# A change to a kernel

A Trainium2 kernel in Tile. Each change is traced through the code before it is run; then its result is given, and at the end why.

## The inputs

From the reference program:

~~~python
D_MODEL = 2048
BATCH = 1
SEQ = 512
DEPTH = 1
DEC_BATCH = 8
DEC_SEQ = 1
PAST_LEN = 4096
PAGE_SIZE = 128
MIX_WIDTH = D_MODEL
DN_WIDTH = MIX_WIDTH // 2
DN_HEADS = 8
DN_HEAD_DIM = DN_WIDTH // DN_HEADS
CONV_W = 4
CHUNK = 64
POOL_WIDTH = MIX_WIDTH - DN_WIDTH
POOL_WINDOWS = (2, 4, 8, 16)
N_POOL_GROUPS = len(POOL_WINDOWS)
POOL_GROUP = POOL_WIDTH // N_POOL_GROUPS
POOL_BUF = max(POOL_WINDOWS) - 1
D_FF = -(-8 * D_MODEL // (3 * 256)) * 256
IN_COLS = 4 * DN_WIDTH + 2 * DN_HEADS + POOL_WIDTH
EPS = 1e-6
kernel_name = "hymba_gdn_pool_decoder_step"
_drawn_inputs = setup_inputs
def setup_inputs(seed: int = 0) -> dict:
    key = jax.random.key(seed)
    ks = jax.random.split(key, 20)
    f32 = jnp.float32
    def nrm(k, shape, scale):
        return jax.random.normal(k, shape, f32) * scale
    x_prompt = nrm(ks[0], (BATCH, SEQ, D_MODEL), 1.0)
    x_sample = nrm(ks[1], (DEC_BATCH, DEC_SEQ, D_MODEL), 1.0)
    state_delta = nrm(ks[2], (DEPTH, DEC_BATCH, DN_HEADS, DN_HEAD_DIM, DN_HEAD_DIM), DN_HEAD_DIM ** -0.5)
    state_conv = nrm(ks[3], (DEPTH, DEC_BATCH, CONV_W - 1, 3 * DN_WIDTH), 1.0)
    state_pool = nrm(ks[4], (DEPTH, DEC_BATCH, POOL_BUF, POOL_WIDTH), 1.0)
    norm_mix = 1.0 + nrm(ks[5], (DEPTH, D_MODEL), 0.02)
    w_in = nrm(ks[6], (DEPTH, D_MODEL, IN_COLS), D_MODEL ** -0.5)
    conv_w = nrm(ks[7], (DEPTH, CONV_W, 3 * DN_WIDTH), CONV_W ** -0.5)
    a_log = jnp.log(jax.random.uniform(ks[8], (DEPTH, DN_HEADS), f32, 1.0, 16.0))
    dt = jnp.exp(jax.random.uniform(ks[9], (DEPTH, DN_HEADS), f32, math.log(1e-3), math.log(1e-1)))
    dt_bias = dt + jnp.log(-jnp.expm1(-dt))
    dn_norm = 1.0 + nrm(ks[10], (DEPTH, DN_HEAD_DIM), 0.02)
    w_pool = nrm(ks[11], (DEPTH, N_POOL_GROUPS, POOL_GROUP, POOL_GROUP), POOL_GROUP ** -0.5)
    pool_scale = 1.0 + nrm(ks[12], (DEPTH, POOL_WIDTH), 0.1)
    w_out = nrm(ks[13], (DEPTH, MIX_WIDTH, D_MODEL), (2 * DEPTH * MIX_WIDTH) ** -0.5)
    norm_ffn = 1.0 + nrm(ks[14], (DEPTH, D_MODEL), 0.02)
    w_gate_up = nrm(ks[15], (DEPTH, D_MODEL, 2 * D_FF), D_MODEL ** -0.5)
    w_down = nrm(ks[16], (DEPTH, D_FF, D_MODEL), (2 * DEPTH * D_FF) ** -0.5)
    norm_final = 1.0 + nrm(ks[17], (D_MODEL,), 0.02)
    return {"x_prompt": x_prompt, "x_sample": x_sample,
            "state_delta": state_delta, "state_conv": state_conv, "state_pool": state_pool,
            "norm_mix": norm_mix, "w_in": w_in, "conv_w": conv_w, "a_log": a_log,
            "dt_bias": dt_bias, "dn_norm": dn_norm, "w_pool": w_pool, "pool_scale": pool_scale,
            "w_out": w_out, "norm_ffn": norm_ffn, "w_gate_up": w_gate_up, "w_down": w_down,
            "norm_final": norm_final}
def setup_inputs(seed=0):
    import zlib
    import numpy as np
    out = dict(_drawn_inputs(seed))
    spreads = {}
    factors = {'dn_norm': 8.0, 'norm_ffn': 5.457, 'norm_final': 2.816}
    for name, (base, spread) in spreads.items():
        noise = np.random.default_rng([zlib.crc32(name.encode()), seed]).standard_normal(out[name].shape)
        drawn = base * np.exp(spread * noise) if base else spread * noise
        out[name] = __import__('jax').numpy.asarray(drawn.astype(out[name].dtype))
    for name, factor in factors.items():
        out[name] = (out[name] * factor).astype(out[name].dtype)
    return out
~~~

## The kernel

This version passes the check below. Parts that the changes do not touch are left out, as marked.

~~~python
from contextlib import ExitStack
import concourse.bass as bass
import concourse.tile as tile
from concourse import mybir
from concourse._compat import with_exitstack
from concourse.masks import make_identity
F32 = mybir.dt.float32
F32R = mybir.dt.float32r
I32 = mybir.dt.int32
AF = mybir.ActivationFunctionType
ALU = mybir.AluOpType
AX = mybir.AxisListType
PSUM = bass.MemoryType.PSUM
DRAM = bass.MemoryType.DRAM
P = 128
D = 2048
KT = D // P
NB = 8
SEQ = 512
NTOK = NB + SEQ
H = 8
NCH = 4
FF = 5632
# ... lines 24 to 30 stand in the diff
SIZES = (7, 7, 8)
HG = 8
BUFS = {
    "ext": 2, "y": 1, "ys": 1, "g3": 3, "junk": 1, "ss": 2, "rr": 2, "nb": 1, "u": 1, "tm": 2, "xt_": 1, "uu": 2,
    "qts": 1, "fq": 2, "aq": 1, "vs": 1, "R": 2, "W": 2, "S": 2, "so": 2, "ro": 2, "s0": 2, "s2": 1, "kd": 4, "st": 2,
}
SKEW = 3
AHEAD = 2000
class Weave:
    def __init__(self):
        self.tracks, self.wait, self.now, self.single, self.feed = ([], []), [0, 0], 0, [], None
    def add(self, task, track=0, delay=0):
        self.tracks[track].append((task, self.now + delay))
    def at(self, step, task):
        self.single.append([step, task])
    def step(self):
        self.now += 1
        if self.feed:
            self.feed(self.now)
        for x in list(self.single):
            if self.now >= x[0]:
                n = next(x[1], None)
                if n is None:
                    self.single.remove(x)
                else:
                    x[0] = self.now + n
        for i, tasks in enumerate(self.tracks):
            self.wait[i] -= 1
            while tasks and self.wait[i] <= 0 and self.now >= tasks[0][1]:
                n = next(tasks[0][0], None)
                if n is None:
                    tasks.pop(0)
# ... lines 63 to 68 left out
def decoder_kernel(ctx, tc, x_prompt, x_sample, state_delta, state_conv, state_pool, norm_mix, w_in,
# ... lines 70 to 73 left out
    te, act, dve, pool, sp = nc.tensor, nc.scalar, nc.vector, nc.gpsimd, nc.sync
    const = ctx.enter_context(tc.tile_pool(name="const", bufs=1))
    dram = ctx.enter_context(tc.tile_pool(name="dram", bufs=1, space=DRAM))
    ps_mm = ctx.enter_context(tc.tile_pool(name="ps_mm", bufs=3, space=PSUM))
    ps_dn = ctx.enter_context(tc.tile_pool(name="ps_dn", bufs=5, space=PSUM))
    wpl = ctx.enter_context(tc.tile_pool(name="wpl", bufs=3))
    xs_ = ExitStack()
    xpl = xs_.enter_context(tc.tile_pool(name="xpl", bufs=1))
    mpl = ctx.enter_context(tc.tile_pool(name="mpl", bufs=1, side="right"))
# ... lines 83 to 102 left out
    xh = xpl.tile([P, KT, NTOK], F32R, name="xh")
    xl = xpl.tile([P, KT, NTOK], F32R, name="xl")
    mixa = mpl.tile([P, 8, NTOK], F32, name="mixa")
    mixb = mpl.tile([P, 8, NTOK], F32, name="mixb")
    mix = [mixa[:, k, :] for k in range(8)] + [mixb[:, k, :] for k in range(8)]
    xhk = [xh[:, k, :] for k in range(KT)]
    xlk = [xl[:, k, :] for k in range(KT)]
    xs_d = dram.tile([KT, P, NTOK], F32, name="xs_d")
    h_d = dram.tile([KT, P, NTOK], F32, name="h_d")
    a_d = dram.tile([FP, P, 8, HALF], F32, name="a_d")
    weave = Weave()
    def granule(view, k0, n, mcols, parts=None):
        raw = wpl.tile([P, HG * P], F32, tag="raw", name="raw")
        hi = wpl.tile([P, HG * P], F32R, tag="hi", name="hi")
        lo = wpl.tile([P, HG * P], F32R, tag="lo", name="lo")
        f = n * mcols
        def load(ks=slice(0, n)):
            sp.dma_start(raw[:, :f].rearrange("p (k c) -> p k c", k=n)[:, ks, :], view[:, k0 + ks.start:k0 + ks.stop, :])
        def cut(eng, r=slice(0, f)):
            if eng is act:
                act.copy(hi[:, r], raw[:, r])
            else:
                dve.tensor_tensor(lo[:, r], raw[:, r], hi[:, r].bitcast(F32), op=ALU.subtract)
        if parts is None:
            with tc.high_priority(offset=AHEAD):
                load()
                cut(act)
                cut(dve)
        else:
            parts.append((load, cut))
        return (hi[:, :f].rearrange("p (k c) -> p k c", k=n),
                lo[:, :f].rearrange("p (k c) -> p k c", k=n))
    def weights(view, K, parts=None):
        ng = -(-K // HG)
# ... lines 137 to 139 left out
        for n in sizes:
            hi, lo = granule(view, k0, n, P, parts)
            for j in range(n):
                out.append((hi[:, j, :], lo[:, j, :]))
# ... lines 144 to 147 left out
    def step(acc, w, hi, lo, ci, i, i0=0):
# ... lines 149 to 154 left out
    def product(w, hi, lo, evict, skew=SKEW, i0=0):
# ... lines 156 to 160 left out
        for i in range(K + skew):
# ... lines 162 to 165 left out
            if i >= skew:
                step(acc, w, hi, lo, 1, i - skew, i0)
                if i < K + skew - 1:
                    weave.step()
        finish(1)
        weave.step()
    def split(hi, lo, src):
        act.copy(hi, src)
        dve.tensor_tensor(lo, src, hi.bitcast(F32), op=ALU.subtract)
    def part(hk, half, k0=0, k1=8):
        return (mixa, mixb)[hk][:, k0:k1, HALF * half:HALF * half + HALF]
    def subtract(dst, a, b):
        n = dst.shape[1]
        for r in (slice(0, n // 2), slice(n // 2, n)):
            dve.tensor_tensor(dst[:, r, :], a[:, r, :], b[:, r, :], op=ALU.subtract)
    def mixed(k0, k1):
        b11, t1, b21, b22 = (part(hk, half, k0, k1) for hk in range(2) for half in range(2))
        subtract(b22, b22, t1)
        subtract(b21, b21, b22)
        return lambda: subtract(t1, b22, b11)
# ... lines 186 to 214 left out
    rb = pre.tile([P, NTOK], F32, name="rb")
    def normed_out(out, acc, c0, c1, base):
        dve.tensor_tensor(out, acc[:, c0 - base:c1 - base], rb[:out.shape[0], c0:c1], op=ALU.mult)
    def stacked(name, bufs=1, side="left"):
        stack = ExitStack()
        return stack, stack.enter_context(tc.tile_pool(name=name, bufs=bufs, side=side, reuse_waits="tile"))
    def form_tiles(pool_, name):
        return tuple(pool_.tile([P, 8, HALF], F32R, name=name + x) for x in "hl")
# ... lines 223 to 228 left out
    fb = mixb.rearrange("p k c -> p (k c)")
    quarters = mixa[:, 0:4, :].rearrange("p k c -> p (k c)").rearrange("p (q c) -> p q c", q=8)
    rows = [mix[m] for m in (4, 5, 10, 11, 12, 13, 14, 15)]
    def load_raw(src, t=None):
        if t is None:
            t = wpl.tile([P, HG * P], F32, tag="raw", name="raw")
        t = t[:, :src.shape[1] * P]
        sp.dma_start(t.rearrange("p (k c) -> p k c", c=P), src)
        return t
    def cut_raw(raw, pool_=wpl):
        n = raw.shape[1]
        hi = pool_.tile([P, HG * P], F32R, tag="hi", name="hi")[:, :n]
        lo = pool_.tile([P, HG * P], F32R, tag="lo", name="lo")[:, :n]
        act.copy(hi, raw)
        dve.tensor_tensor(lo, raw, hi.bitcast(F32), op=ALU.subtract)
        return [x.rearrange("p (k c) -> p k c", c=P) for x in (hi, lo)]
# ... lines 245 to 250 left out
    class Pair:
        def __init__(self, view, out):
            self.view, self.out, self.raw, self.w, self.bank, self.between = view, out, {}, {}, {}, {}
        def load(self, name, t=None):
            self.raw[name] = load_raw(self.view(int(name[1]) - 1, int(name[2]) - 1), t)
        def cut(self, name, pool_=wpl):
            self.w[name] = cut_raw(self.raw[name], pool_)
        def add(self, name):
            r = self.raw
            a, b, dst, op = {"S3": ("A11", "A21", "A21", ALU.subtract), "S2": ("A22", "S3", "A22", ALU.subtract),
                             "S1": ("S2", "A11", "A11", ALU.add), "S4": ("A12", "S2", "A12", ALU.subtract)}[name]
            r[name] = r[dst]
            dve.tensor_tensor(r[name], r[a], r[b], op=op)
        def multiply(self, n):
# ... lines 265 to 267 left out
            for k, task in self.between.get(n, ()):
                if k > k0:
                    passes(self.bank[n], self.w[w], form, stop=False, ks=range(k0, k))
                task()
# ... lines 272 to 275 left out
        def combine(self, n):
            m1, u2, u3 = (cm[:, q, :] for q in range(3))
            b = self.bank
            if n == "M1":
                act.copy(m1, b[n])
# ... lines 281 to 291 left out
        def plain(self, hook):
# ... lines 293 to 297 left out
            for i in range(2):
                act.copy(cm[:, i, :], a[i])
# ... lines 300 to 315 left out
    class LastPair(Pair):
# ... lines 317 to 321 left out
        def add(self, name):
            r = self.raw
            a, b, dst, op = {"S3": ("A11", "A21", "A21", ALU.subtract), "S2": ("A22", "S3", "S3", ALU.subtract),
                             "S1": ("S2", "A11", "A11", ALU.add), "S4": ("A12", "S2", "S2", ALU.subtract)}[name]
            r[name] = r[dst]
            dve.tensor_tensor(r[name], r[a], r[b], op=op)
        def combine(self, n):
# ... lines 329 to 332 left out
            if n == "M1":
                act.copy(m1, p)
# ... lines 335 to 357 left out
    def strassen(pairs, r21, hook, extra, order=FIRST):
# ... lines 359 to 361 left out
        for i, (q, n) in enumerate(steps):
            j = i % 7
            hook(q, j)
            if q + 1 < len(pairs):
                swap = q + 2 == len(pairs) and order is FIRST
                name = {0: "A21", 2: "A11", 3: "A12" if swap else "A22", 4: "A22" if swap else "A12"}.get(j)
                if name:
                    pairs[q + 1].load(name, r21 if name == "A21" else None)
            (p, name), (p4, name4) = block(i + 3), block(i + 4)
            pool_ = extra if i % 4 == 0 else wpl
# ... lines 372 to 382 left out
    c_d = dram.tile([24, P, SEQ], F32, name="c_d")
# ... lines 384 to 386 left out
    gcr_d = dram.tile([H, SEQ], F32, name="gcr_d")
    def columns():
        return pre.tile([P, NTOK], F32, tag="ext", name="ext", bufs=2)
    def stored(o, t):
        pool.tensor_copy(ccs[:, :, t], o[:, 0:NB])
        pool.tensor_copy(ccp[:, :, t], o[:, NTOK - 3:NTOK])
# ... lines 393 to 407 stand in the diff
        if ci:
            stored(o, t)
    def in_cols(t):
        return t * P if t < 32 else 4112 + (t - 32) * P
    class InPair(Pair):
        def __init__(self, t0):
# ... lines 414 to 428 left out
    with tc.tile_pool(name="ph0", bufs=2) as ph0, tc.high_priority(offset=10 * AHEAD), tc.manual_schedule():
# ... lines 430 to 439 left out
        def square_sums(ti, eng, cols=slice(0, D), j=0):
            src, out = xts[ti][:, cols], ss0[:, 2 * ti + j:2 * ti + j + 1]
            sq = ph0.tile([P, D // 2], mybir.dt.bfloat16, name=f"sq{j}", bufs=1)[:, :src.shape[1]]
            if eng is act:
# ... lines 444 to 461 left out
        class Block:
            def __init__(self, ci, j):
                self.ci, self.k = ci, 2 * j
                self.cols = slice(NB + 256 * ci, NB + 256 * ci + 256)
                self.raw = (mixa, mixb)[j // 4][:, self.k % 8:self.k % 8 + 2, self.cols]
# ... lines 467 to 476 left out
            def fetch(self, eng):
                pt = self.pt.rearrange("p (k c) -> p k c", k=2)
                if eng is act:
                    act.copy(self.raw, pt)
                else:
                    dve.tensor_copy(self.raw, pt)
            def high(self):
                for kk in range(2):
                    act.activation(self.hi[:, kk, :], self.raw[:, kk, :], AF.Copy, scale=nmix(self.k + kk))
            def low(self):
                for kk in range(2):
                    dve.scalar_tensor_tensor(self.lo[:, kk, :], self.raw[:, kk, :], nmix(self.k + kk),
                                             self.hi[:, kk, :].bitcast(F32), op0=ALU.mult, op1=ALU.subtract)
        def load_x(ti):
            sp.dma_start(xts[ti], x_prompt[0][P * (ti - 1):P * ti, :])
# ... lines 492 to 494 left out
        raw3 = wpl.tile([P, HG * P], F32, tag="raw", name="raw")
        hi3, lo3 = (ph0.tile([P, HG * P], F32R, name=f"{x}3", bufs=1) for x in ("hi", "lo"))
        w_second += [tuple(x[:, k * P:(k + 1) * P] for x in (hi3, lo3)) for k in range(HG)]
# ... lines 498 to 502 left out
        parts[0][0](slice(2, HG))
# ... lines 504 to 507 left out
        sp.dma_start(raw3.rearrange("p (k c) -> p k c", k=HG), win_view(1024 + P)[:, HG:2 * HG, :])
        sp.dma_start(wba_raw, w_in[0].rearrange("(k p) c -> p k c", p=P)[:, :, 4096:4112])
        sp.dma_start(pr1[96:112, :], norm_ffn[0].rearrange("(t p) -> t p", p=P))
        sp.dma_start(pr1[0:96, :], conv_w[0].rearrange("i (t p) -> (i t) p", p=P))
        sp.dma_start(pr2[0:16, :], norm_final.rearrange("(t p) -> t p", p=P))
        sp.dma_start(pr2[16:24, :], pool_scale[0].rearrange("(t p) -> t p", p=P))
        sp.dma_start(pr2[24:25, :], dn_norm[0:1, :])
        sp.dma_start(adt[:, 0:H], a_log[0:1, :].broadcast_to([P, H]))
        sp.dma_start(adt[:, H:2 * H], dt_bias[0:1, :].broadcast_to([P, H]))
# ... lines 517 to 521 left out
        for x in ("A11", "A21", "A12"):
            plain_pairs[0].load(x)
# ... lines 524 to 535 left out
        def spill(kg):
            m, r = (mixa, mixb)[kg // 2], slice(4 * (kg % 2), 4 * (kg % 2) + 4)
# ... lines 538 to 546 left out
        for h in range(2):
            act.copy((mixa, mixb)[h][:, :, 0:NB],
# ... lines 549 to 551 left out
        for h in range(2):
            r = slice(8 * h, 8 * h + 8)
            dve.tensor_tensor(xms[:, r, :], (mixa, mixb)[h][:, :, 0:NB],
                              prm[:, 96 + 8 * h:104 + 8 * h].rearrange("p (k o) -> p k o", o=1)
                              .broadcast_to([P, 8, NB]), op=ALU.mult)
        act.copy(xh[:, :, 0:NB], xms)
        sb = ph0.tile([P, P], F32, name="sb", bufs=1)
        dve.tensor_scalar(sb, ones, ss0[:, 0:1], None, op0=ALU.mult)
        dve.tensor_tensor(xl[:, :, 0:NB], xms, xh[:, :, 0:NB].bitcast(F32), op=ALU.subtract)
# ... lines 561 to 569 left out
        parts[0][1](act, slice(2 * P, HG * P))
        B[0].low()
        for i in range(17):
# ... lines 573 to 576 left out
            if i == 9:
                act.copy(hi3, raw3)
# ... lines 579 to 584 left out
            if i == 0:
                parts[0][1](dve, slice(2 * P, HG * P))
# ... lines 587 to 603 left out
            if i == 9:
                dve.tensor_tensor(lo3, raw3, hi3.bitcast(F32), op=ALU.subtract)
# ... lines 606 to 654 left out
    with tc.high_priority(offset=9 * AHEAD), tc.manual_schedule():
# ... lines 656 to 662 left out
        r21a, r21b = (xap.tile([P, HG * P], F32, tag=x, name="r21" + x) for x in ("hi", "lo"))
        raw = {"T1": part(0, 1), "T2": part(1, 1), "T3": part(0, 0), "T4": part(1, 0)}
        def make(name, k):
            r = slice(k, k + 2)
            if name == "T3":
                dve.tensor_tensor(raw["T3"][:, r, :], raw["T2"][:, r, :], raw["T3"][:, r, :], op=ALU.subtract)
                return
            less, n0 = {"T1": ("T3", 0), "T2": ("T1", 8), "T4": ("T2", 8)}[name]
            for kk in (k, k + 1):
                dve.scalar_tensor_tensor(raw[name][:, kk, :], raw[name][:, kk, :], nmix(n0 + kk), raw[less][:, kk, :],
                                         op0=ALU.mult, op1=ALU.subtract)
        def split_form(name, k):
            hi, lo = (x[:, k:k + 2, :] for x in forms[name])
            act.copy(hi, raw[name][:, k:k + 2, :])
            dve.tensor_tensor(lo, raw[name][:, k:k + 2, :], hi.bitcast(F32), op=ALU.subtract)
# ... lines 678 to 683 left out
        bas = xap.tile([P, HG * P], F32, tag="lo", name="bas")[:32, 0:NTOK]
        def row(k, a, b):
            return mixa[:, k, HALF + a:HALF + b]
# ... lines 687 to 693 left out
        gr = mixa[:H, 2:4, HALF:HALF + 256]
# ... lines 695 to 783 left out
        plain_pairs[0].load("A22")
        for k in range(8):
            act.activation(raw["T3"][:, k, :], raw["T3"][:, k, :], AF.Copy, scale=nmix(k))
        form("T1")
        logits_out(1)
        def to_plain(step):
            gates(step)
            p = plain_pairs[1]
            if step == 0:
                p.load("A11")
                p.load("A21", r21a)
                p.load("A12")
                for k in range(0, 8, 2):
                    make("T2", k)
            elif step == 1:
                p.load("A22")
# ... lines 800 to 803 left out
        def to_strassen(step):
            gates(5 + step)
            p = pairs[0]
            if step == 0:
                p.load("A11")
                p.load("A22")
                p.load("A21", r21b)
                form("T4")
            elif step == 1:
                p.load("A12")
# ... lines 814 to 820 left out
                p.cut("S3")
                p.add("S2")
        plain_pairs[0].plain(to_plain)
        plain_pairs[1].plain(to_strassen)
        b_order = [t for h in range(H) for t in (h, 16 + h, *{6: (28, 29), 7: (30, 31)}.get(h, ()))] + [36, 37, 38, 39]
        b_raw, b_cut = {}, {}
        def feed_load(n):
# ... lines 828 to 839 stand in the diff
        nparts = []
        w_next = weights(win_view(0), KT, nparts)
# ... lines 842 to 847 stand in the diff
                pool.dma_start(b12, xs_d[0:8].rearrange("k p c -> p k c")[:, :, HALF:])
            if j == 2:
                nparts[1][0]()
            if j == 3:
                nparts[0][0]()
            if j == 6:
                hi, lo = forms["T1"]
# ... lines 855 to 858 left out
                for k in range(8):
                    dve.scalar_tensor_tensor(lo[:, k, :], b12[:, k, :], nmix(k), hi[:, k, :].bitcast(F32),
                                             op0=ALU.mult, op1=ALU.subtract)
        strassen(pairs, fb[:, 0:HG * P], after, xap)
# ... lines 863 to 868 left out
    with ExitStack() as p1:
        gt = p1.enter_context(tc.tile_pool(name="gt", bufs=1))
        d1 = p1.enter_context(tc.tile_pool(name="d1", bufs=1))
        def d1tile(tag, shape, name, dtype=F32):
            return (pre if tag == "ext" else d1).tile(shape, dtype, tag=tag, name=name, bufs=BUFS[tag])
        def scratch(*tags):
            width = {"nb": 1024, "u": 1024}
            tiles = [[d1tile(t, [P, width.get(t, SEQ)], "sc_" + t), 0] for t in tags]
# ... lines 877 to 890 left out
        def load_rows(rows, tags):
            out = []
            r0 = 0
            for tag in tags:
                n = min(rows.shape[0] - r0, SEQ)
                if n < P:
                    nt = d1tile(tag, [P, P], "nt")
                    pool.dma_start(nt[:n, :], rows[r0:r0 + n, :])
                    out.append((r0, [nt[:n, :]]))
                else:
# ... lines 901 to 903 left out
                    out.append((r0, [nt[:, j, :] for j in range(n // P)]))
# ... lines 905 to 916 left out
        def states():
# ... lines 918 to 951 left out
            sp.dma_start(nc_sample[0, :, 0:2, :], state_conv[0, :, 1:3, :])
            sp.dma_start(np_sample[0, :, 0:14, :], state_pool[0, :, 1:15, :])
        utfs = []
        for i in range(2):
            ut = gt.tile([P, 2, NCH, P], F32, name=f"utf{i}")
            pool.memset(ut, 0.0)
            utfs.append(ut)
# ... lines 959 to 961 left out
        kept_d = dram.tile([4, 3, P, SEQ], F32, name="kept_d")
# ... lines 963 to 967 left out
        def ck(c):
            return slice(P * c, P * (c + 1))
        traced = set()
        def qkv_tile(t, w, i0=0):
            o = columns()
            product(w, xhk, xlk, lambda ci, c0, c1, acc: to_columns(o, t, ci, acc), i0=i0)
# ... lines 974 to 985 stand in the diff
                sp.dma_start(x, kept_d[h - 4, i])
        def load_u(h):
            utf = utfs[h % 2].rearrange("p a c j -> p (a c) j")
            for q in range(4):
                r = slice(32 * q, 32 * q + 32)
                sp.dma_start(utf[r, :, r], ud_d[h, q].rearrange("a c s j -> s (a c) j"))
        def load_decay(h):
            gcbs[h] = d1tile("g3", [P, SEQ], "gcb")
            sp.dma_start(gcbs[h], gcr_d[h:h + 1, :].broadcast_to([P, SEQ]))
        def decay(h):
            gcb = gcbs.pop(h)
            dm = d1tile("g3", [P, SEQ], "dm")
            for c in range(NCH):
                dve.scalar_tensor_tensor(dm[:, ck(c)], gcb[:, ck(c)], gcs[:, c, h:h + 1], mneg,
                                         op0=ALU.subtract, op1=ALU.min)
            return gcb, dm
        def squares(src, ss):
            junk = d1tile("junk", [P, P], "junk")
            for c in range(NCH):
# ... lines 1005 to 1016 stand in the diff
            conv[4]()
            yield 1
            _, dm = decay(h)
            yield 1
            conv[5]()
            act.activation(dm, dm, AF.Exp)
# ... lines 1023 to 1037 left out
            kd = kds[h] = d1tile("kd" if h < 4 else "qts", [P, SEQ], "kd")
# ... lines 1039 to 1043 left out
            for c in range(NCH):
                if c == 2:
                    yield 1
                dve.scalar_tensor_tensor(nn[:, ck(c)], gp_[:, ck(c)], fk[:, c:c + 1], dm[:, ck(c)],
# ... lines 1048 to 1050 left out
            nn3 = v3(nn)
            for q in range(4):
                r = slice(32 * q, 32 * q + 32)
                sp.dma_start(nd_d[h, q].rearrange("c s j -> s c j"), nn3[r, :, r])
# ... lines 1055 to 1058 left out
            if not nbs:
                nbs.append(d1tile("nb", [P, 32, 32], "nb"))
            sp.dma_start(nbs[0][16 * h:16 * h + 16].rearrange("p s j -> p (s j)"),
# ... lines 1062 to 1065 left out
            if h >= 4:
                yield 1
                pool.dma_start(kept_d[h - 4, 1], nn)
        def eliminate():
# ... lines 1070 to 1074 left out
            yield 6
            work = 0.0
            for t in range(31, 0, -1):
                w = 32 - t
                tm = d1tile("tm", [P, 256], "tm")
                tv = tm[:, 0:t * w].rearrange("p (s j) -> p s j", j=w)
                dve.tensor_tensor(tv, nb[:, 0:t, t:t + 1].broadcast_to([P, t, w]),
# ... lines 1082 to 1090 stand in the diff
            for hs in (slice(0, 1), slice(1, H)):
                for a, x in enumerate((uf, utr)):
                    sp.dma_start(ud_d[hs, :, a].rearrange("h q c s j -> (h q) c (s j)"),
                                 x[16 * hs.start:16 * hs.stop])
            yield 4
            load_u(0)
            yield 4
            load_u(1)
        def first_qv():
            for f in take_qv(0):
                f()
                yield 1
        def take_qv(h):
            x = [d1tile("s0", [P, 528], "qT")[:, 13:528]]
            q = convolution(x[0], h, y_tile)
            v = []
# ... lines 1107 to 1115 stand in the diff
            if h + 1 < H:
                assert 17 + h in traced
                to_come = take_qv(h + 1)
                to_come.pop(0)()
                del to_come[1:3]
            else:
                to_come = []
            def more():
                if to_come:
                    to_come.pop(0)()
# ... lines 1126 to 1131 left out
            for c in range(NCH):
                te.matmul(xp[:, P * c:P * c + 96], nn[:, ck(c)], tdf[:, c, 0:96], start=True, stop=True)
            xt_ = d1tile("xt_", [P, NCH, 96], "xt_")
            act.copy(xt_, v3(xp)[:, :, 0:96])
            act.activation(dm, dm, AF.Exp)
            cur = d1tile("uu", [P, SEQ], "uu")
# ... lines 1138 to 1141 left out
            qts = d1tile("qts", [P, SEQ], "qts")
# ... lines 1143 to 1147 left out
            for it in range(3):
# ... lines 1149 to 1155 left out
                if it == 0:
# ... lines 1157 to 1161 left out
                    aq = d1tile("aq", [P, SEQ], "aq")
# ... lines 1163 to 1165 left out
                if it == 1:
# ... lines 1167 to 1169 left out
                    vs = d1tile("vs", [P, SEQ], "vs")
                    dve.tensor_tensor(v3(vs), v3(vtp), bc3(ik), op=ALU.mult)
# ... lines 1172 to 1178 left out
            for c in range(NCH):
                if S is None:
                    R = vs[:, ck(c)]
                else:
# ... lines 1183 to 1185 left out
                    with tc.high_priority(offset=AHEAD):
                        dve.scalar_tensor_tensor(R, kp[:, 0:P], negc[:, c, h:h + 1], vs[:, ck(c)],
# ... lines 1188 to 1193 left out
                with tc.high_priority(offset=AHEAD):
                    act.copy(W, wp[:, 0:P])
# ... lines 1196 to 1213 left out
            assert not to_come
            weave.at(weave.now + 1, gate(h, op_, fq, nn))
            if h + 2 < H:
                load_u(h + 2)
            if h == H - 1:
                for task in (conv_out(), sample_norms(), *map(sample_product, range(H)), sample_out()):
                    weave.add(task, 0, max(0, SPLIT + 1 - weave.now))
            sp.dma_start(nd_prompt[0, 0, h], S)
        def gate(h, op_, fq, on):
# ... lines 1223 to 1240 left out
            dve.scalar_tensor_tensor(mix[h][:, NB:NTOK], otp, dnw, mix[h][:, NB:NTOK], op0=ALU.mult, op1=ALU.mult)
# ... lines 1242 to 1244 left out
        def sample_norms():
            take = scratch("aq", "vs", "qts")
# ... lines 1247 to 1271 left out
        def sample_product(h):
            pk = pst()
            for hf in range(2):
                s0 = d1tile("uu", [P, 4, P], "s0")
                sp.dma_start(s0, state_delta[0, 4 * hf:4 * hf + 4, h].rearrange("b k v -> k b v"))
# ... lines 1277 to 1282 left out
        def sample_out():
# ... lines 1284 to 1293 left out
            dve.tensor_tensor(us, vv, ks, op=ALU.subtract)
# ... lines 1295 to 1307 left out
            dve.scalar_tensor_tensor(mixa[:, :, 0:NB], ro.rearrange("p (h b) -> p h b", h=H), dnw, mixa[:, :, 0:NB],
# ... lines 1309 to 1313 left out
            sp.dma_start(u_d, ur)
            yield 1
        def conv_out():
# ... lines 1317 to 1329 left out
            sp.dma_start(nc_prompt[0, 0].rearrange("j (t p) -> (j t) p", p=P), st[:72, :])
# ... lines 1331 to 1337 left out
        def pool_tile(t, operands, w=None):
# ... lines 1339 to 1341 left out
            pe0 = d1tile("s0", [P, 528], "pe0")
            pool.memset(pe0[:, 0:15], 0.0)
            def evict(ci, c0, c1, acc):
# ... lines 1345 to 1347 left out
                else:
                    normed_out(pe0[:, 15 + 256:15 + 512], acc, 264, NTOK, 264)
            product(w, xhk, xlk, evict)
            for _ in pooled(t, pe0, operands):
                if weave.now <= SPLIT:
                    pass
        def pooled(t, pe0, operands):
# ... lines 1355 to 1357 left out
            cur = pe0
            d = 1
            while d < win:
                lo = 15 - (win - 2 * d)
                nxt = d1tile("g3", [P, 528], "pes")
                dve.tensor_tensor(nxt[:, lo:527], cur[:, lo:527], cur[:, lo - d:527 - d], op=ALU.add)
# ... lines 1364 to 1370 stand in the diff
            dve.scalar_tensor_tensor(pw[:, 0:NB], pw[:, 0:NB], 1.0 / win, pcs[:, :, t],
                                     op0=ALU.mult, op1=ALU.subtract)
            hi, lo = operands(t)
            split(hi, lo, pw)
            yield
        def pool_mix(gi, dh, dl):
            hi, lo = granule(wpv[:, gi], 0, 2, 256)
# ... lines 1378 to 1388 left out
        def pool_out():
# ... lines 1390 to 1400 left out
            sp.dma_start(np_prompt[0, 0].rearrange("j (t p) -> (j t) p", p=P), st[:120, :])
        SPLIT = 16 * 23
        splits = {}
        def operands(t):
            gi = t // 2
            if gi not in splits:
                tags = ("ext", "ext") if gi % 2 == 0 else ("nb", "u")
                tags = {2: ("ext", "ext"), 3: ("nb", "u"), 1: ("ext", "ext"), 0: ("nb", "u")}[gi]
                dh = [d1tile(x, [P, NTOK], "dh", F32R) for x in tags]
                dl = [d1tile("kd", [P, NTOK], "dl", F32R) for _ in range(2)]
                splits[gi] = dh, dl
            return splits[gi][0][t % 2], splits[gi][1][t % 2]
        def weights_of(i):
            return b_cut.pop(2 * i) + b_cut.pop(2 * i + 1)
        def pool_tiles(ts, i=None):
            for t in ts:
                pool_tile(t, operands, weights_of(i) if i else None)
                i = i and i + 1
                if t % 2:
                    weave.add(pool_mix(t // 2, *splits[t // 2]), 1, 18 if t == 5 else 12 if t > 1 else 7)
        with tc.high_priority(offset=8 * AHEAD), tc.manual_schedule():
            weave.feed = feed
# ... lines 1423 to 1432 stand in the diff
                load_decay(0)
                yield 8
                for h in range(H):
                    yield from delta(h)
            weave.at(D0 - 8, deltas())
            for i, t in enumerate(b_order[:20]):
                w = weights_of(i) if i else w_next
                if t >= 24:
                    z_tile(t - 24, w)
                else:
# ... lines 1443 to 1448 stand in the diff
        weave.add(pool_mix(3, *splits[3]), 1, 12)
        pool_tiles((2, 3, 0, 1))
        weave.add(pool_out(), 0, 6)
        order = [*range(8), 14, 15, 12, 13, 10, 11, 8, 9]
        subtract(part(0, 1), part(0, 1), part(0, 0))
        for k in order[:14]:
# ... lines 1455 to 1465 left out
        for i in range(KT + SKEW):
            if i == 14:
                weave.finish(1)
# ... lines 1469 to 1474 left out
            weave.step()
# ... lines 1476 to 1483 left out
    sqa = p2a.tile([P, NTOK], F32, name="sqa")
    rb2 = p2a.tile([P, NTOK], F32, name="rb2")
# ... lines 1486 to 1504 left out
    def to_dram(fp):
        q = quarters
        pool.tensor_tensor(q[:, 4:8:2, :], q[:, 1:4:2, :], q[:, 0:2, :], op=ALU.subtract)
        pool.tensor_tensor(q[:, 5, :], q[:, 3, :], q[:, 4, :], op=ALU.subtract)
        pool.tensor_tensor(q[:, 7, :], q[:, 2, :], q[:, 5, :], op=ALU.subtract)
# ... lines 1510 to 1513 left out
        s0 = ssp.tile([P, 4, P], F32, tag="s0", name="s0")
# ... lines 1515 to 1523 left out
        pool.tensor_tensor(s0, s0, eg, op=ALU.mult)
        pool.tensor_tensor(ub, ub, s0, op=ALU.add)
# ... lines 1526 to 1544 left out
    def spread(half, dg):
        pb = pst()[:, :HALF]
        te.matmul(pb, ones, dg, start=True, stop=True)
        act.copy(rb2[:, HALF * half:HALF * half + HALF], pb)
# ... lines 1549 to 1552 left out
    def normed(hk, half, k0, k1, eng=dve):
        x, rb = part(hk, half, k0, k1), rb2[:, HALF * half:HALF * half + HALF]
        eng.tensor_tensor(x, x, rb.rearrange("p (o c) -> p o c", o=1).broadcast_to([P, k1 - k0, HALF]), op=ALU.mult)
    def mix_t1(k0, k1, eng=dve):
        x = part(0, 0, k0, k1)
        eng.tensor_tensor(x, part(0, 1, k0, k1), x, op=ALU.subtract)
    def cut_form(name, src, k0=0, k1=8):
        hi, lo = forms[name]
        cuts = [slice(k, k + 2) for k in range(k0, k1, 2)]
        for r in cuts:
            act.copy(hi[:, r, :], src[:, r, :])
        for r in cuts:
            dve.tensor_tensor(lo[:, r, :], src[:, r, :], hi[:, r, :].bitcast(F32), op=ALU.subtract)
    clock, ready, weigh = [0], [], []
    def out_pair(m0):
        def out(i, half, a, b):
# ... lines 1569 to 1571 left out
            if half:
                ready.append((m0 + i, clock[0]))
        return Pair(lambda i, j: wov[:, 8 * j:8 * j + 8, (m0 + i) * P:(m0 + i + 1) * P], out)
    def squares_out(now=False):
        while ready and (now or ready[0][1] + 1 < clock[0]):
            m, _ = ready.pop(0)
            sq = p2.tile([P, NTOK], F32, tag="sq", name="sq")
            act.activation(sq, mix[m], AF.Square)
            pool.dma_start(h_d[m], mix[m])
            (dve if now else pool).tensor_tensor(sqa, sqa, sq, op=ALU.add)
            weigh.append((m, clock[0] + 3))
        while weigh and (now or weigh[0][1] <= clock[0]):
            m, _ = weigh.pop(0)
# ... lines 1585 to 1588 left out
    r21o = fb[:, 6 * NTOK:6 * NTOK + HG * P]
    xr = p2.tile([P, NTOK], F32, name="xr")
    sp.dma_start(xr, xs_d[8])
    raw9 = [load_raw(wov[:, 8 * k:8 * k + 8, 9 * P:10 * P]) for k in range(2)]
    ops[0].load("A11")
    w9 = [cut_raw(raw9[0]), cut_raw(raw9[1], sc0)]
    ops[0].load("A22")
    ops[0].load("A12")
# ... lines 1597 to 1601 left out
    ops[0].load("A21", r21o)
# ... lines 1603 to 1615 left out
    halves = slice(0, HALF), slice(HALF, NTOK)
# ... lines 1617 to 1622 left out
    weigh.append((8, 0))
# ... lines 1624 to 1632 left out
    ready.append((9, 2))
    def between(q, j):
# ... lines 1635 to 1639 left out
        if q == len(ops) - 1:
            for x in {0: ("+A21",), 2: ("+A11",), 3: ("+A12",), 4: ("+A22",), 5: ("A11",), 6: ("A21",)}.get(j, ()):
                if x[0] == "+":
                    last.load(x[1:], r21o if x == "+A21" else None)
                else:
                    last.cut(x)
            if j == 5:
                gu[0].load("A11")
# ... lines 1648 to 1652 left out
    def place(pair, name, hold):
        hi, lo = (hold.rearrange("p k c -> p (k c)")[:, j * HG * P:(j + 1) * HG * P] for j in range(2))
        raw = pair.raw[name]
        act.copy(hi, raw)
        dve.tensor_tensor(lo, raw, hi.bitcast(F32), op=ALU.subtract)
        pair.w[name] = [x.rearrange("p (k c) -> p k c", c=P) for x in (hi, lo)]
    def high(name, src, k):
        act.copy(forms[name][0][:, k:k + 2, :], src[:, k:k + 2, :])
    def low(name, src, k):
        hi, lo = forms[name]
        dve.tensor_tensor(lo[:, k:k + 2, :], src[:, k:k + 2, :], hi[:, k:k + 2, :].bitcast(F32), op=ALU.subtract)
# ... lines 1664 to 1670 left out
    def minus(dst, a, b):
        def make(k):
            r = slice(k, k + 2)
            dve.tensor_tensor(dst[:, r, :], a[:, r, :], b[:, r, :], op=ALU.subtract)
# ... lines 1675 to 1678 left out
    def finish(i, half, acc):
        c = slice(HALF * half, HALF * half + HALF)
        add_to(i, half, acc)
        sq = p2.tile([P, NTOK], F32, tag="sq", name="sq")[:, c]
# ... lines 1683 to 1688 left out
    gu[0].load("A21")
    passes(acc_a[0], w["A11"], "B11")
    last.cut("A22", sc0)
    gu[1].load("A11")
# ... lines 1693 to 1698 left out
    gu[1].load("A21")
# ... lines 1700 to 1702 left out
    gu[0].load("A12")
# ... lines 1704 to 1712 left out
    gu[0].load("A22")
# ... lines 1714 to 1724 left out
    sg = cmp_.tile([P, 2, NTOK], F32, name="sg")
# ... lines 1726 to 1734 left out
    halves = slice(0, HALF), slice(HALF, NTOK)
# ... lines 1736 to 1740 left out
    gu[1].load("A12")
# ... lines 1742 to 1754 left out
    gu[1].load("A22")
    passes(a1[0], w1["A11"], "B11", ks=range(2, 8))
    for j in range(2):
        for c in halves:
            act.copy(sg[:, j, c], a0[j])
    gu[0].cut("A22", sc0)
    gu[2].load("A11")
# ... lines 1762 to 1766 left out
    for j in range(2):
        act.copy(cm[:, j, :], a1[j])
# ... lines 1769 to 1780 left out
    gu[2].load("A22")
# ... lines 1782 to 1785 left out
    gu[2].load("A21", mixa[:, 4:6, :].rearrange("p k c -> p (k c)")[:, 0:HG * P])
# ... lines 1787 to 1805 left out
    gu[2].load("A12")
# ... lines 1807 to 1814 left out
    def fetch(name, part_):
        n = SIZES[part_]
        staged[name] = []
        for r in range(0, n, 2):
            k = min(2, n - r)
            if part_ == 0:
                st = rows[len(spare) % len(rows)]
                spare.append(name)
# ... lines 1823 to 1831 left out
        hi, lo = forms[name]
# ... lines 1833 to 1837 left out
    def squares(now=False):
# ... lines 1839 to 1848 left out
    def add_up(eng=dve, n=9):
# ... lines 1850 to 2056 left out
def kernel(**inputs):
# ... lines 2058 to 2064 left out
    for name in _INS:
        a = _np.ascontiguousarray(inputs[name])
        arrays[f"in_{name}_dram"] = a
        args.append(nc.dram_tensor(f"in_{name}_dram", a.shape, _mybir.dt.from_np(a.dtype), kind="ExternalInput").ap())
    for i, (shape, dtype) in enumerate(_OUTS):
        dt = _mybir.dt.from_np(_np.dtype(dtype))
        args.append(nc.dram_tensor(f"out_{i}_dram", shape, dt, kind="ExternalOutput").ap())
# ... lines 2072 to 2075 left out
~~~

## The check

Each version is built for the chip and then run in the instruction-level simulator with its race detector on. The run must end, and the outputs must be finite and agree with the reference within bounds. A version can fail by a data race, a semaphore race, a deadlock, NaN or inf, wrong values, a read of memory that it has not written, or a refusal by the build. The simulator fills memory that was never written with NaN and refuses most reads of bytes that still belong to an earlier tile. Tile gives a tile its slot at its first write; tiles of one tag take their slots in the order in which the code first writes them, while other ready work may be reordered; a deadlock over slots is found when the kernel is built. The race detector takes semaphore waits and drains, with what follows from them, as order. Queue order serves between TensorE's matmuls and transposes, except in the row-tile case below; on another engine it does not order a compute instruction's write after an earlier compute instruction's read, whatever the distance. It also counts as data races, when nothing orders them, two engines on one PSUM bank and 32-partition quadrant, reads included; two matmuls from different row tiles of one tiling mode into one bank and quadrant; and two Pool instructions in which different Q7 cores both read or both write the same 16 partitions, the cores being counted from each operand's start partition. A wait on an engine's compute instruction covers its earlier compute instructions. Most reads of SBUF or PSUM bytes last written under another tensor's name are refused, padding included.

## Change 1, to the kernel above

~~~diff
--- before.py
+++ after.py
@@ -24,7 +24,7 @@
 FT = FF // P
 EPS = 1e-6
 POOLBUF = 15
-KS, ELIM, D0 = (-5, 8, 21, 33, 44, 55, 66, 77), 104, 154
+KS, ELIM, D0 = (4, 16, 28, 40, 52, 64, 76, 88), 111, 171
 CHUNKS = ((0, 264), (264, 520))
 HALF = NTOK // 2
 FP = FT // 2
@@ -393,15 +393,17 @@
         pool.dma_start(c_d[t], o[:, NB:NTOK])
     def convolution(x, t, place):
         ys = []
-        def load():
+        def load(eng=pool):
             pool.memset(x[:, 0:3], 0.0)
-            pool.dma_start(x[:, 3:3 + SEQ], c_d[t])
+            eng.dma_start(x[:, 3:3 + SEQ], c_d[t])
         def first():
             ys.append(place())
             act.activation(ys[0], x[:, 0:SEQ], AF.Copy, scale=cw(0, t))
         def tap(i):
             return lambda: dve.scalar_tensor_tensor(ys[0], x[:, i:i + SEQ], cw(i, t), ys[0], op0=ALU.mult, op1=ALU.add)
         return [load, first, tap(1), tap(2), tap(3), lambda: act.activation(x[:, 3:3 + SEQ], ys[0], AF.Silu)]
+    def place_k(h):
+        return (mixb[:, h, :] if h < 4 else mixa[:, 4 + (h - 4) % 3, :])[:, NB - 3:NTOK]
     def to_columns(o, t, ci, acc):
         c0, c1 = CHUNKS[ci]
         normed_out(o[:, c0:c1], acc, c0, c1, c0)
@@ -828,12 +830,18 @@
             if n // 2 < len(b_order):
                 b_raw[n] = load_raw(win_view(in_cols(b_order[n // 2]))[:, HG * (n % 2):HG * (n % 2) + HG, :])
         def feed_cut(n):
-            if n in b_raw:
-                hi, lo = cut_raw(b_raw.pop(n))
-                b_cut[n] = [(hi[:, k, :], lo[:, k, :]) for k in range(HG)]
+            hi, lo = [wpl.tile([P, HG * P], F32R, tag=x, name=x) for x in ("hi", "lo")]
+            raw = b_raw.pop(n)
+            b_cut[n] = [tuple(x[:, P * k:P * k + P] for x in (hi, lo)) for k in range(HG)]
+            act.copy(hi, raw)
+            return lambda: dve.tensor_tensor(lo, raw, hi.bitcast(F32), op=ALU.subtract)
+        low_parts = []
         def feed(now):
-            if (now + 10) % 8 == 0 and (now + 10) // 8 >= 2:
-                feed_cut((now + 10) // 8)
+            if low_parts:
+                low_parts.pop()()
+            n = (now + 11) // 8
+            if (now + 11) % 8 == 0 and n in b_raw:
+                low_parts.append(feed_cut(n))
             if now % 8 == 0:
                 feed_load(now // 8 + 3)
         b12 = mixb[:, 4:8, :].rearrange("p k c -> p (k c)").rearrange("p (k c) -> p k c", k=8)
@@ -842,6 +850,12 @@
         def after(q, j):
             if (q, j) == (0, 1):
                 gates(10)
+            if (q, j) == (2, 1):
+                for h in range(2, 7):
+                    convolution(place_k(h), 8 + h, None)[0](sp)
+            if (q, j) == (2, 4):
+                for h in range(2):
+                    convolution(place_k(h), 8 + h, None)[0](sp)
             if q < len(pairs) - 1:
                 return
             if j == 0:
@@ -974,12 +988,8 @@
             traced.add(t)
         def y_tile():
             return d1tile("y", [P, SEQ], "y")
-        def places(h):
-            if h < 4:
-                a, b = mixb[:, h, :], mixb[:, 4 + h, :]
-            else:
-                a, b = mixa[:, 4 + (h - 4) % 3, :], mixa[:, 7, :] if h % 2 == 0 else d1tile("vs", [P, SEQ], "nn")
-            return a[:, NB - 3:NTOK], b[:, 0:SEQ]
+        def place_n(h):
+            return (mixb[:, 4 + h, :] if h < 4 else d1tile("vs", [P, SEQ], "nn") if h % 2 else mixa[:, 7, :])[:, 0:SEQ]
         def come_back(h):
             kd = kds[h] = d1tile("kd", [P, SEQ], "kd")
             for i, x in enumerate((mixb[:, h % 4, NB:NTOK], mixb[:, 4 + h % 4, 0:SEQ], kd)):
@@ -1005,12 +1015,12 @@
                 act.activation(junk, src[:, ck(c)], AF.Square, accum_out=ss[:, c:c + 1])
         nbs = []
         def keys(h):
-            x, nn = places(h)
+            x, nn = place_k(h), place_n(h)
             kT = x[:, 3:3 + SEQ]
             conv = convolution(x, 8 + h, y_tile)
-            conv[0]()
             load_decay(h)
-            yield 5
+            if h == 6:
+                convolution(place_k(7), 15, None)[0](sp)
             for f in conv[1:4]:
                 f()
                 yield 1
@@ -1082,9 +1092,9 @@
                                   u[:, t:t + 1, t:32].broadcast_to([P, t, w]), op=ALU.mult)
                 dve.tensor_tensor(u[:, 0:t, t:32], u[:, 0:t, t:32], tv, op=ALU.subtract)
                 work += 0.34 + t * w / 480
-                if work > 0.55:
-                    yield int(work / 0.55)
-                    work %= 0.55
+                if work > 0.48:
+                    yield int(work / 0.48)
+                    work %= 0.48
             ut = d1tile("nb", [P, 32, 32], "ut")
             dve.tensor_copy(ut, u.rearrange("p s j -> p j s"))
             utr = ut.rearrange("p s j -> p (s j)")
@@ -1107,9 +1117,9 @@
             def load_v():
                 x.append(d1tile("s2", [P, 528], "vT")[:, 13:528])
                 v.extend(convolution(x[1], 16 + h, y_tile))
-                v[0]()
+                v[0](sp)
                 qvs[h] = [a[:, 3:3 + SEQ] for a in x]
-            return [q[0], load_v, lambda: None, lambda: None, *q[1:5], lambda: (q[5](), v[1]()), *[lambda i=i: v[i]() for i in range(2, 6)]]
+            return [lambda: q[0](sp), load_v, lambda: None, lambda: None, *q[1:5], lambda: (q[5](), v[1]()), *[lambda i=i: v[i]() for i in range(2, 6)]]
         def delta(h):
             kT, nn, kd = mixb[:, h % 4, NB:NTOK], mixb[:, 4 + h % 4, 0:SEQ], kds[h]
             qT, vT = qvs[h]
@@ -1364,7 +1374,7 @@
                 cur = nxt
                 d *= 2
             dve.tensor_tensor(cur[:, 15:15 + win - 1], cur[:, 15:15 + win - 1], rcnt[:, gi, 0:win - 1], op=ALU.mult)
-            pw = d1tile("y", [P, NTOK], "pw")
+            pw = mixb[:, t % 2, :]
             dve.scalar_tensor_tensor(pw[:, NB:NTOK], cur[:, 15:527], 1.0 / win, pe0[:, 15:527],
                                      op0=ALU.mult, op1=ALU.subtract)
             dve.tensor_tensor(pw[:, 0:NB], spv[:, :, t], pcs[:, :, t], op=ALU.add)
@@ -1423,10 +1433,7 @@
             weave.add(states())
             for h in range(H):
                 task = keys(h)
-                if KS[h] < 0:
-                    weave.at(KS[h] + next(task), task)
-                else:
-                    weave.at(KS[h], task)
+                weave.at(KS[h], task)
             weave.at(ELIM - 12, first_qv())
             weave.at(ELIM - 6, eliminate())
             def deltas():
@@ -1443,6 +1450,7 @@
                     qkv_tile(t, w, 0 if i else 8)
             pool_tiles((4, 5, 6), 20)
             w_last = weights_of(23)
+            assert not low_parts
             weave.feed = None
         p1.enter_context(tc.manual_schedule(engines={mybir.EngineType.PE}))
         pool_tile(7, operands, w_last)
~~~

### Trace

1. Hunks in order.
- KS, ELIM and D0 move the weave steps of keys, elimination and deltas.
- `load(eng=pool)` lets the queue of the `c_d[t]` read be chosen; `place_k` names rows of `mixb`/`mixa`.
- `feed_cut` splits each cut. The ACT copy comes at `(now + 11) % 8 == 0` and the DVE subtract one step later, through `low_parts`.
- `after` loads `c_d[10..14]` at (2,1) and `c_d[8..9]` at (2,4).
- `places` becomes `place_n`.
- `keys` loses its load and its `yield 5`; keys(6) loads head 7.
- The elimination pace goes from 0.55 to 0.48.
- q and v loads go on sp.
- `pw` leaves tag `y` for `mixb[:, t % 2, :]`.
- The negative-KS branch goes, and `assert not low_parts` is added.

2. Cut timing. Group n is cut at now = 8n-11 and its low part at 8n-10. n=2: copy at 5, subtract at 6. n=20: 149 and 150. n=47: 365 and 366. Product i starts at 16i and pops 2i and 2i+1. Group 2i+1 is cut at 16i-3 and finished at 16i-2, so `weights_of` finds both keys with `lo` already issued. For i=23 the pop is at 368, two steps after the last subtract, and the assert holds.

3. Slots of `raw`, `hi` and `lo`, three each. `feed_load(now // 8 + 3)` loads group n at 8n-24. The next user of its raw slot is group n+3 at 8n, after the subtract at 8n-10. Slot `hi` of group n was held by group n-3, whose last second-chunk step falls near 8(n-3)+7 = 8n-17, before 8n-11. The guard `n in b_raw` covers small n and n=48. `low_parts` holds at most one entry, since it is popped at the next step.

4. Is `c_d` written before the early loads? `b_order` holds q 0..7, v 16..23, z 28..31 and pool 36..39. Pool 32..35 is computed later by `pool_tiles((2, 3, 0, 1))`. That leaves k 8..15 and z 24..27. Tiles 8 and 9 have their weights in the first phase (`win_view(1024 + P)`), so ten tiles, or five pairs, remain. Two are plain, so `pairs` has three entries and q=2 is the last. With k pairs ahead of z pairs, 14 and 15 are the q=0 pair. The `InPair` start tiles are left out, so this order is the likely reading only.

5. Do the early loads overwrite live rows? `fb[:, 0:HG * P]` spans flat 0..1023, which is row 0 and row 1 up to column 503. It holds A21 of the next pair, loaded at j=0 of q=0 and q=1 only. Rows 0 and 1 are overwritten at (2,4). Cuts are prepared by `block(i + 3)`, so at j=4 of the last pair every cut and add is already traced. Rows 2 and 3 start at flat 1040, outside `fb`'s slice. `b12` is rows 4 to 7 and is disjoint. `mixa` rows 4 to 6 overlap the gate scratch columns; `gates(10)` runs at (0,1), earlier. The T4 form is cut in `to_strassen(0)`. No live reader of these rows is printed after (2,1).

6. Convolution operands. `convolution(place_k(h), 8 + h, None)[0](sp)` calls only the load, so `place` is never called. The memset fills x[:, 0:3], columns 5..7, and the DMA fills 8..519: a width of 512, with taps reading up to 515 of the 515 columns. Memset and DMA touch disjoint columns. `keys` then calls `conv[1:4]`, 4 and 5 on the same bytes under the same tile name. An SP load after a Pool-issued store of `c_d` is a cross-queue dependency. The Trainium skill's page "DMA: Bandwidth & Descriptors" requires a wait on the first DMA's completion; `c_d` is a Tile tile, so that wait is generated.

7. Head 7 shares `mixa` row 4 with head 4: 4+(7-4)%3 = 4. Its load is now at step 76 and keys(4) starts at 52, a gap of 24. keys(7) starts at 88 and has to be done around elimination at 105+6, so its length is at most about 23. The old gap was 77-44 = 33 including the five idle steps. Head 4's reads and its keep in `kept_d` should be traced before 76; the yields in between are partly left out. Head 5 is in row 5 and head 6 in row 6, loaded once.

8. Tag `y` has one slot. keys(h) holds it from its first step to `conv[5]`, about six steps, and KS are 12 apart. first_qv starts at 99 and takes `y` at 103, while keys(7) gives it up near 94.

9. Elimination. The summed work is 31·0.34 + 5456/480 = 21.9. Divided by 0.48 that is about 46 steps, so 111 goes to about 157. `load_u(0)` follows near 161 and `load_u(1)` near 165. `deltas` starts at 163, yields 8, and delta(0) begins at 171, after both. For `assert 17 + h in traced` at delta(0), tile 17 is item 3, evicted near 64. Tile 23 is item 17, traced by 288, before delta(6) even at 20 steps per head.

10. `pw` in `mixb` rows 0 and 1. Pool tile 4 is evicted near 336 and writes row 0, which held head 4's keys for delta(4). Tile 5 near 352 writes row 1, used by delta(5). At 24 steps a head those deltas end near 291 and 315; at 28 they end at 311 and 339. Both stay ahead. `pw` writes NB:NTOK and 0:NB, all 520 columns, before `split` reads them. Tiles 0 and 1 use the same rows before `pool_mix(0)` writes its output, which reads only `dh` and `dl`. `pool_mix(2)` waits to 370 and `pool_mix(3)` to about 396, while delta(7) ends near 363 (24 steps) or 395 (28).

11. Could the shift of 17 steps deadlock slots? Tag `s0` has two: qT(h), qT(h+1), then `pe0`. pe0 of tile 4 is allocated at 320. At 24 steps, qT7 is allocated at 315, before pe0, which then waits only for qT6. At 25 or more the order turns, and qT7 would need qT6's early release while its `q[1]` sits on ACT. The delta's length is left out, so this stays open. In tag `kd`, with four slots, kd6, kd7 and two `dl` fit. In `g3`, two `pes` plus one `gcb` fit at a late phase of delta(6). Moving `pw` off `y` removes the collision with delta(6)'s convolution near 336.

12. `place_n` gives the same rows as the old second result: even heads from 4 use `mixa` row 7, odd ones `vs`. In `take_qv`, the list keeps its length of 13, and `del to_come[1:3]` still removes the two empty entries.

13. Weighing. No certain fault is met. What remains is possible: a slot cycle on `s0` or `g3` around step 320 to 352, then stale keys if head 7's load came too early. The riskiest new access is the write of `mixb[:, t % 2, :]` beside the deltas, closed by `kT ... = mixb[:, h % 4, NB:NTOK]` with deltas 6 and 7 on rows 2 and 3 by then. The forecast is a pass, with deadlock as the main alternative.

Verdict before the run: it passes the check (chance of passing: 71 in 100).

### Result

The version passed the check. It also gave the right result on a Trainium2 chip.

## Why change 1 passed

A near version deadlocked:

~~~text
DeadlockException: Deadlock detected!
Tile pe0_6237 (needed by I-6238, InstMemset from kernel.py::1353) is waiting for a slot of tag 's0' of pool 'd1' (bufs=2); all of that tag's slots are held by pe0_5976, qT_6063.
Tile raw_6403 (needed by I-6404, InstDMACopy from kernel.py::236) is waiting for a slot of tag 'raw' (without tag= or offset=, a tile's tag is its name) of pool 'wpl' (bufs=3); all of that tag's slots are held by raw_6102, raw_6217, raw_6333.
Tile pw_6227 (needed by I-6228, InstTensorScalarPtr from kernel.py::1378) is waiting for a slot of tag 'y' of pool 'd1' (bufs=1); all of that tag's slots are held by y_6191.
[cut]
~~~

From that version to this one:

~~~diff
--- before.py
+++ after.py
@@ -1020,5 +1020,5 @@
             conv = convolution(x, 8 + h, y_tile)
             load_decay(h)
-            if h == 5:
+            if h == 6:
                 convolution(place_k(7), 15, None)[0](sp)
             for f in conv[1:4]:
@@ -1375,5 +1375,5 @@
                 d *= 2
             dve.tensor_tensor(cur[:, 15:15 + win - 1], cur[:, 15:15 + win - 1], rcnt[:, gi, 0:win - 1], op=ALU.mult)
-            pw = d1tile("y", [P, NTOK], "pw")
+            pw = mixb[:, t % 2, :]
             dve.scalar_tensor_tensor(pw[:, NB:NTOK], cur[:, 15:527], 1.0 / win, pe0[:, 15:527],
                                      op0=ALU.mult, op1=ALU.subtract)
~~~

The place most likely to break is the pool tile's `pw`, issued in the middle of a delta. In the near version it was `d1tile("y", [P, NTOK], "pw")`, and tag `y` has `bufs=1`. Its message says `pw_6227` waits for `y`, held by `y_6191`, a convolution buffer. `pe0_6237` waits for `s0`, held by `pe0_5976` and `qT_6063`. `pw` is computed from `pe0`, so the older `pe0` cannot be freed first. The `raw` wait is likely a consequence.

Likely, `y_6191` is the q or v convolution that `more()` spreads over a delta. Its remaining taps stand after `pw` in the code, under `tc.manual_schedule()`, so on DVE `pw` waits for instructions behind it. The message does not name them.

The version that passes writes `pw = mixb[:, t % 2, :]` and asks for no `y` slot. The other line that differs, `h == 5` against `h == 6`, only moves head 7's load into a row of `mixa` and takes no slot of a tag in the message. Those rows served heads 4 and 5. The last deltas read rows 2 and 3 through `mixb[:, h % 4, NB:NTOK]`.

The kernel before the change also had `pw` in `y`. There `D0` was 154, not 171, so the deltas met the pool tiles at another phase, which likely protected it.

The rule, from the check and the message: a tile waits for a slot of its tag, and a cycle of such waits is refused at build.

The trace in hindsight. Step 11 decided it, in one sentence: "Moving `pw` off `y` removes the collision with delta(6)'s convolution near 336." That is the near version's failure, though the head and the step number are estimates. Step 10 closed the new rows.

Recounted: 13 tasks in `take_qv`, 5456/480 + 10.54 = 21.9, and delta(6) at 315 for 24 steps a head, 321 for 25.

Steps 4, 5, 7, 10 and 11 rest in part on left-out lines or assumed delta lengths. The pass settles the doubts on `s0`, `g3` and head 7's early load. In the near version a `qT` stood between two `pe0` tiles, so the turned order that step 11 feared likely occurs, and does no harm once `pw` has left `y`.

To carry over. When woven tasks are shifted in a manually scheduled kernel, check each single-slot tag for a tile whose first write lands between the first write and last use of another task's tile.
